# A change to a kernel

A Trainium2 kernel in Tile. Each change is traced through the code before it is run; then its result is given, and at the end why.

## The inputs

From the reference program:

~~~python
D_MODEL = 1024
BATCH = 1
SEQ = 256
DEPTH = 2
REL_BUCKETS = 32
REL_MAX_EXACT = 16
REL_MAX_DIST = 128
ATTN_HEADS = 8
GLA_HEADS = 4
GLA_DK = 64
GLA_DV = 128
GLA_RANK = 16
GLA_TAU = 16.0
GLA_CHUNK = 64
SWA_HEADS = ATTN_HEADS
SWA_KV_HEADS = 2
SWA_DH = 64
SWA_WINDOW = 128
MOBA_HEADS = ATTN_HEADS
MOBA_KV_HEADS = 2
MOBA_DH = 128
MOBA_BLOCK = 256
MOBA_TOPK = 3
MOBA_Q_CHUNK = 32
EPS = 1e-6
A_WIDTH = GLA_HEADS * GLA_DV
B_WIDTH = SWA_HEADS * SWA_DH
C_WIDTH = MOBA_HEADS * MOBA_DH
EVEN_WIDTH = A_WIDTH + B_WIDTH
EVEN_SPLITS = (GLA_HEADS * GLA_DK, GLA_HEADS * GLA_DK, A_WIDTH, GLA_RANK, A_WIDTH,
               B_WIDTH, SWA_KV_HEADS * SWA_DH, SWA_KV_HEADS * SWA_DH, B_WIDTH)
EVEN_COLS = 2832
ODD_SPLITS = (C_WIDTH, MOBA_KV_HEADS * MOBA_DH, MOBA_KV_HEADS * MOBA_DH, C_WIDTH)
ODD_COLS = 2560
N_EVEN = (DEPTH + 1) // 2
N_ODD = DEPTH // 2
PLE_DIM = 256
N_EVEN_2 = (DEPTH + 1) // 2
N_ODD_2 = DEPTH // 2
DA_HEADS = 4
DA_HEAD_DIM = 64
ROPE_THETA = 500000.0
def setup_inputs(seed=0):
    out = dict(first_inputs(seed))
    for name, value in second_inputs(seed + 1).items():
        if name != "x":
            out[name + "_2"] = value
    for name, value in third_inputs(seed + 2).items():
        if name != "x":
            out[name + "_3"] = value
    return out
def setup_inputs(seed=0):
    import zlib
    import numpy as np
    out = dict(_drawn_inputs(seed))
    spreads = {}
    factors = {'c_ln_b_2': 2.748,
     'attn_norm_g_3': 2.7,
     'mla_q_norm_g_3': 8.0,
     'mla_kv_norm_g_3': 8.0,
     'ffn_norm_g_3': 4.087,
     'final_norm_g_3': 2.979}
    for name, (base, spread) in spreads.items():
        noise = np.random.default_rng([zlib.crc32(name.encode()), seed]).standard_normal(out[name].shape)
        drawn = base * np.exp(spread * noise) if base else spread * noise
        out[name] = jnp.asarray(drawn.astype(out[name].dtype))
    for name, factor in factors.items():
        out[name] = (out[name] * factor).astype(out[name].dtype)
    return out
~~~

## The kernel

This version passes the check below. Parts that the changes do not touch are left out, as marked.

~~~python
import itertools
import math
from contextlib import ExitStack, contextmanager
import numpy as np
import concourse.bass as bass
import concourse.tile as tile
from concourse import mybir
F32 = mybir.dt.float32
F32R = mybir.dt.float32r
I32 = mybir.dt.int32
U32 = mybir.dt.uint32
AF = mybir.ActivationFunctionType
ALU = mybir.AluOpType
AX = mybir.AxisListType
PSUM = bass.MemoryType.PSUM
DRAM = bass.MemoryType.DRAM
P = 128
D = 1024
NEG = -1.0e30
FF = 2816
NE = 8
# ... lines 22 to 38 left out
    def put(name, a):
        o, w = PK_OFF[name]
        assert a.shape[1] == w, name
        pk[:a.shape[0], o:o + w] = a
# ... lines 43 to 66 left out
def expert_tiles(I):
    T = np.empty((NE, FF // P * 3 // 2, P, 2 * D), np.float32)
    for e in range(NE):
        n = 0
        for g0 in range(0, FF // P, 4):
# ... lines 72 to 80 left out
def host_layout(I):
    return {
        "moe": expert_tiles(I),
# ... lines 84 to 90 left out
        "positions_2": np.ascontiguousarray(I["positions_2"].reshape(2, P).T),
    }
def t5_bucket(n):
    n = np.maximum(n, 0)
    nf = np.maximum(n, 1).astype(np.float32)
    large = 16 + (np.log(nf / np.float32(16)) / np.float32(math.log(8.0)) * np.float32(16)).astype(np.int32)
    large = np.minimum(large, 31)
    return np.where(n < 16, n, large)
CONSTS = {
# ... lines 100 to 106 stand in the diff
for _g, _l in CONSTS.items():
    _o = 0
    for _n, _w in _l:
        C_OFF[_n] = (_g, _o, _w)
        _o += _w
    C_W[_g] = _o
def constants():
    f = np.float32
    p = np.arange(P)
    C = {g: np.zeros((P, w), f) for g, w in C_W.items()}
    def put(name, a):
        g, o, w = C_OFF[name]
        C[g][:a.shape[0], o:o + w] = a
    put("ident", np.eye(P, dtype=f))
    j = np.arange(256)
    put("caus", np.where(j[None] <= p[:, None] + 128, 0.0, NEG).astype(f))
    g = np.ones((P, 512), f)
    g[:, ::64] = 0.0
    put("gmask", g)
    s, c = p[:, None], p[None]
    put("bd", ((s <= c) & (s // 64 == c // 64)).astype(f))
    put("ones", np.ones((P, P), f))
# ... lines 129 to 134 stand in the diff
    dist = 255 - np.arange(384)
    put("bk_onehot", (t5_bucket(dist)[None] == np.arange(32)[:, None]).astype(f))
    put("bk_mask", np.broadcast_to(np.where(dist >= 0, 0.0, NEG), (8, 384)).astype(f))
    put("wmask", np.where(j[None] > p[:, None], 0.0, NEG).astype(f))
    kk = np.arange(272)
    put("m3", np.where(kk[None] <= 144 + p[:, None], 0.0, NEG).astype(f))
    pos = np.arange(272, dtype=f)
    inv = {n: np.power(f(10000.0), -np.arange(n, dtype=f) / f(n)).astype(f) for n in (32, 16)}
    d = p % 64
    ang = (pos[None] * inv[32][d % 32][:, None]).astype(f).astype(np.float64)
    put("c64", np.cos(ang).astype(f))
    put("s64", (np.where(d >= 32, -1.0, 1.0)[:, None] * np.sin(ang)).astype(f))
# ... lines 147 to 159 left out
class NextX:
# ... lines 161 to 163 left out
        s.pair = k.x_later(tag, later) if later else k.x_pair(tag, [P, 8, width])
# ... lines 165 to 171 left out
    def half(s, i, squares=True):
# ... lines 173 to 183 left out
    def squares(s, i):
        k, nc, h = s.k, s.k.nc, s.k.h
        cs = slice(512 * i, 512 * i + 512)
# ... lines 187 to 193 left out
    def end(s):
# ... lines 195 to 216 left out
class Last:
# ... lines 218 to 221 left out
    def half(s, t):
        k, nc, h = s.k, s.k.nc, s.k.h
        ssq, ms = k.ts(2), k.ts(1)
        cs = [slice(512 * i, 512 * i + 512) for i in range(2)]
# ... lines 226 to 237 left out
    def end(s):
        pass
class RouterX:
    def __init__(s, k, keep):
        s.k, s.keep = k, keep
# ... lines 243 to 248 left out
    def half(s, i, fill=lambda n: None):
# ... lines 250 to 252 left out
        ps = [k.mm([P, 2, 256]) for _ in range(2)]
# ... lines 254 to 269 left out
    def rows(s, i):
        k, nc, h = s.k, s.k.nc, s.k.h
        cs = slice(512 * i, 512 * i + 512)
# ... lines 273 to 276 left out
    def squares(s, i):
        k, nc, h = s.k, s.k.nc, s.k.h
        cs = slice(512 * i, 512 * i + 512)
# ... lines 280 to 284 left out
        s.ones, s.tris = s.keep([P, 128], F32R), s.keep([P, 128], F32R)
        nc.scalar.copy(s.ones, k.c("ones"))
        nc.gpsimd.tensor_tensor(out=s.tris, in0=k.c("trilT"), in1=k.ident, op=ALU.subtract)
    def rms_ops(s):
        k, nc = s.k, s.k.nc
        s.rR, rr = s.keep([P, 2, 2], F32R), s.keep([P, 2])
        ms = k.ts(2)
# ... lines 292 to 295 left out
        yield from k.rsqrt_ops(rr, ms, 2)
        nc.vector.tensor_copy(s.rR[:, :, 0], rr)
        yield
        nc.vector.tensor_tensor(out=s.rR[:, :, 1], in0=rr, in1=s.rR[:, :, 0].bitcast(F32), op=ALU.subtract)
        s.d = s.keep([P, 2])
        nc.vector.tensor_tensor(out=s.d, in0=s.m8[:, :, 1], in1=s.m8[:, :, 0], op=ALU.subtract)
        yield
# ... lines 303 to 310 stand in the diff
        for _ in range(4):
            between()
        for t in range(2):
            nc.vector.max(s.m8[:, t], s.lg[:, t])
        between()
        for t in range(2):
            nc.vector.max_index(ix[:, t], s.m8[:, t], s.lg[:, t])
        between()
        nc.vector.tensor_copy(ixf, ix)
        between()
        nc.vector.tensor_tensor(out=o12, in0=k.c("iota8")[:, None, None, :].to_broadcast([P, 2, 2, 8]),
                                in1=ixf[:, :, 0:2, None].to_broadcast([P, 2, 2, 8]), op=ALU.is_equal)
        between()
        nc.vector.tensor_tensor(out=s.AmR, in0=s.o1, in1=s.o2, op=ALU.add)
# ... lines 325 to 330 stand in the diff
        nc.tensor.matmul(ps[:, 1], lhsT=s.tris, rhs=s.AmR[:, 1], start=False, stop=True, skip_group_check=True)
# ... lines 332 to 372 stand in the diff
            k.nc.sync.dma_start(raw, src[:, cs])
            return raw, kp, w
        at = k.raws[k.nraw % len(k.raws)]
        if i == 0 and isinstance(at, Halves) and n + 1 not in s.early and n + 1 not in s.where:
            raw = at.both(k.nm("raw"))
# ... lines 378 to 384 stand in the diff
        k.nc.sync.dma_start(raw, src[:, cs])
        return raw, kp, w
    def ahead(s, n, pool=None):
        if n not in s.early:
# ... lines 389 to 396 stand in the diff
        while len(s.ready) < s.k.NH and s.n < len(s.todo):
            s.fetch()
        return s.ready.pop(0)
class OfTwo:
    def __init__(s, tiles, i):
        s.tiles, s.i = tiles, i
    def __getitem__(s, k):
        return s.tiles[k // 4][:, k % 4, s.i]
class InTurn:
    def __init__(s, pools):
        s.pools = list(pools)
    def tile(s, shape, dt, tag, name):
        s.pools.append(s.pools.pop(0))
        return s.pools[-1].tile(shape, dt, tag="one", name=name)
    def keep(s):
        s.pools.pop()
# ... lines 413 to 415 left out
    def tile(s, shape, dt, tag, name):
        if s.n % 2 == 0:
            s.t = s.make(name)
        s.n += 1
        return s.t[:, :D] if s.n % 2 else s.t[:, D:]
# ... lines 421 to 426 left out
class K:
    UE = 1024
    def __init__(s, ctx, tc, A):
        s.tc, s.nc, s.A = tc, tc.nc, A
# ... lines 431 to 435 left out
        s.wr, s.wh, s.wl = s.halves(pool("wr", s.NR // 2)), pool("wh", s.NH), pool("wl", s.NH)
# ... lines 437 to 458 left out
        return Halves(lambda name: pool.tile([P, 2 * D], F32, tag="raw", name=name))
# ... lines 460 to 463 left out
    def phase(s, name, b8=0, b4=0, b2=0, b1=0, raw=0, hl=0, ring=None, ps=(("mm", 4), ("acc", 2), ("fil", 2)), extra=()):
        with ExitStack() as st:
            pool = lambda nm, bufs, **kw: st.enter_context(
                s.tc.tile_pool(name=f"{name}_{nm}", bufs=bufs, reuse_waits="tile", **kw))
# ... lines 468 to 485 left out
    def in_order(s):
        bb = s.nc.cur_bb
        ins = bb.bb.instructions
        last = ins[-1] if len(ins) else None
        yield
        assert s.nc.cur_bb is bb
        at = 0
        if last is not None:
            at = next(k for k in reversed(range(len(ins))) if ins[k] is last) + 1
        if s.chain[0] is not bb:
            s.chain = (bb, {})
        for i in ins[at:]:
            if i.engine in (mybir.EngineType.PE, mybir.EngineType.DVE, mybir.EngineType.Activation):
                prev = s.chain[1].get(i.engine)
                if prev is not None:
                    s.tc.add_manual_dep(i, prev, mybir.DependencyInfo(mybir.DependencyClass.NoSync, mybir.DependencyReason.DATA),
# ... lines 502 to 506 left out
    def c(s, name):
        g, o, w = C_OFF[name]
        return s.ct[g][:, o:o + w]
# ... lines 510 to 517 left out
    def nm(s, b):
        s.n += 1
        return f"{b}{s.n}"
    def t8(s, shape, dt=F32):
        return s.b8.tile(shape, dt, tag="b8", name=s.nm("b8_"))
    def t4(s, shape, dt=F32):
        return s.b4.tile(shape, dt, tag="b4", name=s.nm("b4_"))
    def t2(s, shape, dt=F32):
        if s.b2 is None:
            return s.t4(shape, dt)
        return s.b2.tile(shape, dt, tag="b2", name=s.nm("b2_"))
    def t1(s, shape, dt=F32):
        return s.one.tile(shape, dt, name=s.nm("one_"))
    def t1p(s, shape, dt=F32):
        return s.b1.tile(shape, dt, tag="b1", name=s.nm("b1_"))
    def ts(s, n=8, dt=F32):
        return s.sm.tile([P, n], dt, tag="sm", name=s.nm("sm_"))
    def ps(s, tag, shape=(P, 512)):
        return s.psp[tag].tile(list(shape), F32, tag=tag, name=s.nm(tag))
    def mm(s, shape=(P, 512)):
        return s.ps("mm", shape)
    def acc(s, shape=(P, 512)):
        return s.ps("acc", shape)
    def x_later(s, tag, n):
        ts = [s.xp.tile([P, 8 * 272], F32R, tag=f"{tag}{q}", name=s.nm(f"{tag}{q}_")) for q in "hl"]
        return tuple(t[:, n:n + 2048].rearrange("p (a b) -> p a b", a=8) for t in ts)
    def x_pair(s, tag, shape):
        return tuple(s.xp.tile(shape, F32R, tag=f"{tag}{q}", name=s.nm(f"{tag}{q}_")) for q in "hl")
    def load(s, srcs, kper, n, raw=None):
        m = kper * n
        if raw is None:
            raw = s.raws[s.nraw % len(s.raws)].tile([P, s.UE], F32, tag="raw", name=s.nm("raw"))
            s.nraw += 1
        v, o = raw[:, :m].rearrange("p (k n) -> p k n", k=kper), 0
        for src in srcs if isinstance(srcs, tuple) else (srcs,):
            w = src.shape[1]
# ... lines 554 to 560 stand in the diff
            i = s.nhl % len(s.his)
            s.nhl += 1
            hi = s.his[i].tile([P, s.UE], F32R, tag="hi", name=s.nm("hi"))
            lo = s.los[i].tile([P, s.UE], F32R, tag="lo", name=s.nm("lo"))
        else:
            hi, lo = to
        if pad:
# ... lines 568 to 574 stand in the diff
        return v(hi), v(lo)
    def pieces(s, W, k0, kc, c0, n):
        kper = max(1, min(kc, s.UE // n))
        return [(k, W[(k0 + k) * P:(k0 + min(k + kper, kc)) * P, c0:c0 + n], min(kper, kc - k)) for k in range(0, kc, kper)]
    def units(s, W, k0, kc, c0, n, pre=()):
        for part in s.parts(W, k0, kc, c0, n, pre):
            yield from part
    def parts(s, W, k0, kc, c0, n, pre=()):
        for i, (k, src, kp) in enumerate(s.pieces(W, k0, kc, c0, n)):
            raw = pre[i] if i < len(pre) else s.load(src, kp, n)
            hi, lo = s.split(*raw)
            yield [(k + j, hi[:, j], lo[:, j]) for j in range(kp)]
    def mm3(s, out, lh, ll, rh, rl, start, stop, skip=False):
        nc = s.nc
        nc.tensor.matmul(out, lhsT=lh, rhs=rh, start=start, stop=False, skip_group_check=skip)
        nc.tensor.matmul(out, lhsT=ll, rhs=rh, start=False, stop=False, skip_group_check=skip)
        nc.tensor.matmul(out, lhsT=lh, rhs=rl, start=False, stop=stop, skip_group_check=skip)
# ... lines 592 to 608 left out
        for k, hi, lo in s.units(W, 0, kc, c0, n):
# ... lines 610 to 613 left out
        for _ in s.rsqrt_ops(y, ms, n, rows):
# ... lines 615 to 620 left out
        nc.vector.tensor_scalar(ti, ms.bitcast(I32), 1, None, op0=ALU.logical_shift_right)
# ... lines 622 to 625 left out
        for _ in range(3):
# ... lines 627 to 640 left out
    def split_ps(s, hi, lo, ps, scale):
        nc = s.nc
        if scale is None:
            nc.scalar.copy(hi, ps)
            nc.vector.tensor_tensor(out=lo, in0=ps, in1=hi.bitcast(F32), op=ALU.subtract)
        else:
            nc.scalar.activation(hi, ps, AF.Copy, scale=scale)
            nc.vector.scalar_tensor_tensor(lo, ps, scale, hi.bitcast(F32), op0=ALU.mult, op1=ALU.subtract)
# ... lines 649 to 654 left out
        ps = s.mm([P, 2, P])
# ... lines 656 to 658 left out
            nc.tensor.matmul(ps[:, t], lhsT=s.c("ones"), rhs=dg[:, t], start=(t == 0), stop=True, skip_group_check=True)
# ... lines 660 to 668 left out
        for nb in range(2):
# ... lines 670 to 681 left out
    def probs(s, q, k, add, heads, init, st, ns=(128, 256)):
        nc = s.nc
        mx, neg, sm = st
        E = [s.t2([P, 2, n]) for n in ns]
        c0 = 2 * heads[0]
        ps = [s.mm([P, sum(ns)]) for _ in heads]
# ... lines 688 to 712 left out
    def ahead(s, n, first, second, depth=2):
        got = [first(i) for i in range(min(depth, n))]
# ... lines 715 to 718 left out
    def attend(s, q, k, v, add, init, st, O, meta=None):
        nc = s.nc
        m = 0 if meta is None else 16
        def first(j):
            E = s.probs(q, k, add, (2 * j, 2 * j + 1), init, st, (128 + m, 256 + m))
            if m:
                for t in range(2):
                    nc.gpsimd.tensor_copy(meta[:, t, 2 * j:2 * j + 2], E[t][:, :, :m])
            return E
        def second(j, E):
            PT = [s.probs_T(E[0][:, i, m:], E[1][:, i, m:], i) for i in range(2)]
            for i in range(2):
                h = 2 * j + i
                nc.tensor.matmul(O[0][:, h], lhsT=PT[i][:, 0], rhs=v(h, 0), start=(h == 0), stop=False, skip_group_check=True)
                nc.tensor.matmul(O[1][:, h], lhsT=PT[i][:, 1], rhs=v(h, 0), start=(h == 0), stop=False, skip_group_check=True)
                nc.tensor.matmul(O[1][:, h], lhsT=PT[i][:, 2], rhs=v(h, 1), start=False, stop=False, skip_group_check=True)
# ... lines 735 to 737 left out
    def head_norm(s, ops, gate=None, rg=None):
# ... lines 739 to 770 left out
        ps = s.mm()
# ... lines 772 to 795 left out
    def even(s):
        nc, A = s.nc, s.A
        h = s.h
        W = A["w_in_even"][0]
        X = s.x.pair
        ad = s.mm()
        ag = [s.acc(), s.acc()]
        for k, hi, lo in s.units(W, 0, 8, 1024, 528):
# ... lines 804 to 835 left out
        nc.scalar.activation(az, az, AF.Exp, scale=-1.0)
# ... lines 837 to 846 left out
        nc.scalar.activation(eb, bsf, AF.Exp, scale=1.0 / 16)
        nc.scalar.activation(enb, bsf, AF.Exp, scale=-1.0 / 16)
        dlf = dl.rearrange("p a b -> p (a b)")
        nc.scalar.activation(dlf, dlf, AF.Exp, scale=1.0 / 16)
# ... lines 851 to 903 left out
        ops = []
# ... lines 905 to 928 left out
        half = lambda h_: slice(h_ % 2 * 64, h_ % 2 * 64 + 64)
# ... lines 930 to 937 left out
        _, neg, sm = st
# ... lines 939 to 955 left out
    def odd(s):
        nc, A = s.nc, s.A
        h = s.h
        W = A["w_in_odd"][0]
        X, r = s.x.pair, s.x.r
        kps, vp = s.mm([P, 2, 256]), s.acc([P, 2, 256])
        for k, hi, lo in s.units(W, 0, 8, 1024, 512):
# ... lines 963 to 978 left out
        def first(j):
            return s.probs(lambda h_, t: qT[:, h_, t * P:(t + 1) * P], lambda h_, n: kT[:, h_ // 4, :n],
                           lambda h_, t: s.Bm[:, h_, 128 * (1 - t):], (2 * j, 2 * j + 1), lambda h_, t: -3.0e38, st)
        def second(j, E):
            nc.vector.reciprocal(rs[:, 4 * j:4 * j + 4], st[2][:, 4 * j:4 * j + 4])
            for t in range(2):
                for i in range(2):
                    c = 4 * j + 2 * t + i
                    if t == 0:
                        nc.scalar.activation(E[t][:, i], E[t][:, i], AF.Copy, scale=rs[:, c:c + 1])
                    else:
                        nc.vector.tensor_scalar(E[t][:, i], E[t][:, i], rs[:, c:c + 1], None, op0=ALU.mult)
            PT = [s.probs_T(E[0][:, i], E[1][:, i], i) for i in range(2)]
            o = s.acc([P, 2, 256])
            for i in range(2):
                vv = lambda c: cv[:, c, j // 2 * 128:j // 2 * 128 + 128]
                nc.tensor.matmul(o[:, i], lhsT=vv(0), rhs=PT[i][:, 0:2], start=(i == 0), stop=False, skip_group_check=True)
                nc.tensor.matmul(o[:, i, 128:], lhsT=vv(1), rhs=PT[i][:, 2], start=False, stop=True, skip_group_check=True)
            nc.scalar.activation(oT[:, 2 * j:2 * j + 2], o, AF.Copy, scale=0.5)
# ... lines 998 to 1017 left out
        nblocks = FF // P
        groups = [(0, 2)] + [(g, 4) for g in range(2, nblocks, 4)]
        def second(g0, nblk, hp):
            end = g0 + nblk == nblocks
            us = s.units(w2, g0, nblk, 0, D)
            for group in ([list(us)] if end else [[u] for u in us]):
                for a in range(2):
                    for b in range(2):
                        t, nb = (a, b) if nx.rows else (b, a)
                        cs = slice(nb * 512, (nb + 1) * 512)
                        for k, hi, lo in group:
                            s.mm3(o[t][nb], hp[0][:, k, t * P:(t + 1) * P], hp[1][:, k, t * P:(t + 1) * P],
                                  hi[:, cs], lo[:, cs], g0 + k == 0, g0 + k == nblocks - 1)
                        if end:
                            nc.vector.scalar_tensor_tensor(h[:, t, cs], o[t][nb], x.r[:, t:t + 1], h[:, t, cs], op0=ALU.mult, op1=ALU.add)
                    if end:
                        nx.half(a)
        for g0, nblk in groups:
# ... lines 1036 to 1058 left out
    def ple_pre(s, i, pT, pp, tag, nbs=(0, 1)):
        for nb in nbs:
# ... lines 1061 to 1063 left out
    def halve(s, pp, nb, o, ts=(0, 1)):
        for t in ts:
            s.nc.scalar.activation(pp[:, t, nb * 512:(nb + 1) * 512], o[t], AF.Copy, scale=0.5)
    def ple(s, i, x, pp, nx, pre=((), ()), tags=("acc", "acc")):
        nc, A = s.nc, s.A
# ... lines 1069 to 1071 left out
        for nb in range(2):
# ... lines 1073 to 1088 left out
        ang, k, t, sn, cs = (s.t1([P, 16]) for _ in range(5))
# ... lines 1090 to 1093 left out
        rest = 2 * math.pi
# ... lines 1095 to 1100 left out
        nc.scalar.activation(t, ang, AF.Sin, scale=0.5)
# ... lines 1102 to 1104 left out
    def c0(s):
        nc, A = s.nc, s.A
        h = s.h
        W = A["a_w_in_2"][0]
        s.first_x(s.p("ln_mix0"), "final_gain")
        X, r = s.x.pair, s.x.r
        sn, cs = s.trig()
        lam, la, sub8 = s.ts(2), s.t1([P, 1]), s.t1([P, 1])
        lt = s.t2([P, 64])
        lp = s.p_of_phase("lam")
# ... lines 1115 to 1124 left out
            o = [s.ps(("acc", "fil")[i]) for _ in range(2)]
# ... lines 1126 to 1154 left out
        ops = [s.acc([P, 4, 128]), s.acc([P, 4, 128])]
        st = s.stats(8)
        rs = s.t1([P, 16])
        half = lambda m: slice(m % 2 * 64, m % 2 * 64 + 64)
        def first(hh):
            return s.probs(lambda m, t: qT[half(m), m // 2, t * P:(t + 1) * P], lambda m, n: kT[half(m), m // 2, :n],
                           lambda m, t: s.c("caus")[:, 128 * (1 - t):], (2 * hh, 2 * hh + 1), lambda m, t: -3.0e38, st)
        def second(hh, E):
            r4 = rs[:, 4 * hh:4 * hh + 4]
            nc.vector.reciprocal(r4, st[2][:, 4 * hh:4 * hh + 4])
            nc.vector.tensor_scalar(r4[:, 1:4:2], r4[:, 1:4:2], la, None, op0=ALU.mult)
            for t in range(2):
                e1, e2 = E[t][:, 0], E[t][:, 1]
                nc.scalar.activation(e2, e2, AF.Copy, scale=r4[:, 2 * t + 1:2 * t + 2])
                nc.vector.scalar_tensor_tensor(e1, e1, r4[:, 2 * t:2 * t + 1], e2, op0=ALU.mult, op1=ALU.subtract)
            PT = s.probs_T(E[0][:, 0], E[1][:, 0], hh)
            vv = lambda c: v[:, c, hh * P:(hh + 1) * P]
            nc.tensor.matmul(ops[0][:, hh], lhsT=PT[:, 0], rhs=vv(0), start=(hh == 0), stop=True, skip_group_check=True)
            nc.tensor.matmul(ops[1][:, hh], lhsT=PT[:, 1], rhs=vv(0), start=(hh == 0), stop=False, skip_group_check=True)
            nc.tensor.matmul(ops[1][:, hh], lhsT=PT[:, 2], rhs=vv(1), start=False, stop=True, skip_group_check=True)
# ... lines 1175 to 1200 left out
    def block2a(s):
        with s.tc.tile_pool(name="b2a_pp", bufs=1) as ppp:
            pp = ppp.tile([P, 2, D], F32, name="pp")
# ... lines 1204 to 1212 left out
    def block2b(s):
        with ExitStack() as st:
            pool = lambda nm, bufs, **kw: st.enter_context(s.tc.tile_pool(name="b2b_" + nm, bufs=bufs, **kw))
            ring, kp = s.halves(pool("xr", 5)), pool("pp", 1)
            b4 = [pool(f"b4{i}", 1, reuse_waits="tile") for i in range(4)]
            xw, xt = pool("xw", 1), pool("xt", 1)
            keep = lambda shape, dt=F32: kp.tile(shape, dt, name=s.nm("keep"))
            pq = InTurn([pool("pq", 1, reuse_waits="tile")])
            ps = [pool(f"ps{i}", 1, space=PSUM, reuse_waits="tile") for i in range(8)]
            with s.phase("gm", b8=2, b2=2, ring=(ring, 10), ps=dict(mm=InTurn(ps[:4]), acc=InTurn(ps[4:6]), fil=InTurn(ps[6:]))):
                s.b4 = InTurn(b4)
                s.consts("cm", kp)
                nc = s.nc
                nc.gpsimd.memset(keep([P, 72]), 0.0)
                t = xt.tile([P, 4, 256], F32R, tag="raw", name=s.nm("pT"))
                pT = s.ple_in(1, (t[:, 0:2], t[:, 2:4]))
                units, rest, pp = s.gm(pT, pq, keep, xw.tile([P, 8, 128], F32, tag="raw", name=s.nm("wst")))
# ... lines 1230 to 1239 stand in the diff
                s.x3()
                s.b4 = InTurn(b4[1:])
                s.ple(1, nx, pp, s.x, pre, ("acc", "ab"))
    def ple_fill(s, i, pT, tags, out, w0):
        w = [s.split(*s.load(s.A["ple_proj_2"][i][:, nb * 512:(nb + 1) * 512], 2, 512),
                     to=None if nb else [w0[:, q] for q in range(2)]) for nb in range(2)]
        yield
        for nb, (hi, lo) in enumerate(w):
            o = [s.ps(tags[nb]) for _ in range(2)]
            out.append(o)
# ... lines 1250 to 1253 left out
    def gm(s, pT, pq, keep, wst):
        nc, A = s.nc, s.A
        h = s.h
        s.first_x(s.p("ln_mix1"))
        X, r = s.x.pair, s.x.r
        W = A["c_w_in_2"][0]
# ... lines 1260 to 1262 left out
            o = [s.ps(("acc", "fil")[pn % 2]) for _ in range(2)]
# ... lines 1264 to 1272 left out
                nc.gpsimd.tensor_tensor(out=wst, in0=wst, in1=s.c("trilT")[:, None, :].to_broadcast([P, 8, 128]), op=ALU.mult)
# ... lines 1274 to 1301 left out
        units = Units(s)
        for n in range(4, 7):
            units.ahead(n, s.b4)
        sums = []
# ... lines 1306 to 1309 left out
        for nb in range(2):
# ... lines 1311 to 1319 left out
            if nb == 0:
                x.half(0)
# ... lines 1322 to 1324 left out
            with s.in_order():
                units.fetch()
                units.fetch()
                x.half(1, fill)
                x.squares(1)
                x.rows(1)
                x.route(fill)
# ... lines 1332 to 1338 stand in the diff
    def moe(s, units, ring, rest):
        nc, A, tc = s.nc, s.A, s.tc
        x = s.x
        s.experts(units, rest)
        w = A["ple_gate_2"][1]
        raws, s.raws = s.raws, [s.wr]
# ... lines 1345 to 1352 stand in the diff
        nx.half(0)
# ... lines 1354 to 1367 stand in the diff
                cs = slice((j + c) * P, (j + c + 1) * P)
# ... lines 1369 to 1376 stand in the diff
                nc.tensor.transpose(ps[:, t * P:(t + 1) * P], G[:, t, i].bitcast(F32), s.ident)
            for t in range(2):
                nc.tensor.matmul(ps[:, 256:258], lhsT=G[:, t, i], rhs=x.rR[:, t], start=(t == 0), stop=(t == 1), skip_group_check=True)
# ... lines 1380 to 1386 stand in the diff
        after = []
        def piece():
            for a in [a for a in after if a[0] == 0]:
                after.remove(a)
                a[1]()
            for a in after:
# ... lines 1393 to 1411 stand in the diff
            cs = slice(nb * 512, (nb + 1) * 512)
# ... lines 1413 to 1419 stand in the diff
                g.y.extend(s.acc() for _ in range(2))
            us = [units.take() for _ in range(2)] if end else None
            for u in range(1 if end else g.n):
# ... lines 1423 to 1432 stand in the diff
                            s.split_ps(Yp[0][:, 0], Yp[0][:, 1], g.y[nb], None)
                        if last:
                            put()
                        else:
                            after.append([4 * nb + 1, put])
                        for t in range(2):
                            after.append([0 if last else 4 * nb + 3 + t, lambda nb=nb, t=t, Yp=Yp: scatter(g, nb, t, Yp[0])])
                if u in hooks:
                    hooks[u]()
                piece()
# ... lines 1443 to 1459 stand in the diff
                            for _ in x.rms:
                                pass
                        units.fetch()
                        todo[1]()
# ... lines 1464 to 1506 stand in the diff
        with s.in_order():
            work(rest)
    def rope_T(s, ps, ct, st, perm, out, scale=1.0):
        nc = s.nc
        m, n = ps.shape[1], ps.shape[2]
        a, b = s.t2([P, m, n]), s.t2([P, m, n])
        bc = lambda x: x[:, None, :].to_broadcast([P, m, n])
        nc.vector.scalar_tensor_tensor(b, ps, scale, bc(st), op0=ALU.mult, op1=ALU.mult)
        nc.vector.scalar_tensor_tensor(a, ps, scale, bc(ct), op0=ALU.mult, op1=ALU.mult)
# ... lines 1516 to 1518 left out
    def rope_tok(s, e, x, c, sn, outs=None):
        rows, g, half = x.shape[0], x.shape[1], x.shape[2] // 2
# ... lines 1521 to 1556 left out
        nc, A = s.nc, s.A
        s.x = s.next_x(s.p("attn_norm"), "final_norm_2", width=272, off=16)
        X = s.x.pair
# ... lines 1560 to 1572 left out
    def mix3(s):
        nc, A = s.nc, s.A
        h = s.h
        s.consts("c3")
        W = A["w_in_3"][0]
# ... lines 1578 to 1585 left out
        X, r = s.x.pair, s.x.r
# ... lines 1587 to 1667 left out
        o = [[s.ps(tg, [P, 384]) for _ in range(2)] for tg in ("acc", "fil")]
# ... lines 1669 to 1685 left out
        (_, hi, lo), = s.units(A["w_ukv_3"][0], 0, 1, 0, 1024)
# ... lines 1687 to 1739 left out
        half = lambda h_: slice(h_ % 2 * 64, h_ % 2 * 64 + 64)
# ... lines 1741 to 1756 left out
    I = {k: np.asarray(v) for k, v in inputs.items()}
# ... lines 1758 to 1763 left out
    arrays, A = {}, {}
# ... lines 1765 to 1767 left out
        A[name] = nc.dram_tensor(f"in_{name}_dram", a.shape, mybir.dt.from_np(a.dtype), kind="ExternalInput").ap()
# ... lines 1769 to 1773 left out
~~~

## The check

Each version is built for the chip and then run in the instruction-level simulator with its race detector on. The run must end, and the outputs must be finite and agree with the reference within bounds. A version can fail by a data race, a semaphore race, a deadlock, NaN or inf, wrong values, a read of memory that it has not written, or a refusal by the build. The simulator fills memory that was never written with NaN and refuses most reads of bytes that still belong to an earlier tile. Tile gives a tile its slot at its first write; tiles of one tag take their slots in the order in which the code first writes them, while other ready work may be reordered; a deadlock over slots is found when the kernel is built. The race detector takes semaphore waits and drains, with what follows from them, as order. Queue order serves between TensorE's matmuls and transposes, except in the row-tile case below; on another engine it does not order a compute instruction's write after an earlier compute instruction's read, whatever the distance. It also counts as data races, when nothing orders them, two engines on one PSUM bank and 32-partition quadrant, reads included; two matmuls from different row tiles of one tiling mode into one bank and quadrant; and two Pool instructions in which different Q7 cores both read or both write the same 16 partitions, the cores being counted from each operand's start partition. A wait on an engine's compute instruction covers its earlier compute instructions. Most reads of SBUF or PSUM bytes last written under another tensor's name are refused, padding included.

## Change 1, to the kernel above

~~~diff
--- before.py
+++ after.py
@@ -100,7 +100,7 @@
     "ck": [("ident", 128), ("caus", 256), ("ones", 128), ("invf", 8)],
     "ce": [("gmask", 512), ("bd", 128), ("swap64", 128)],
     "cr": [("bk_onehot", 384), ("bk_mask", 384), ("wmask", 256)],
-    "cm": [("trilT", 128), ("iota128", 128), ("iota8", 8)],
+    "cm": [("trilT", 128), ("iota128", 128), ("iota8", 8), ("iota64", 128), ("fold", 64), ("rank", 8)],
     "c3": [("m3", 272), ("c64", 272), ("s64", 272), ("swap32", 128), ("tq", 288), ("sel", 128), ("hm", 8)],
 }
 C_OFF, C_W = {}, {}
@@ -129,6 +129,9 @@
     invf = (f(500000.0) ** (-np.arange(0, 16, 2, dtype=f) / f(16))).astype(f)
     put("invf", np.broadcast_to(invf, (P, 8)))
     put("iota128", np.broadcast_to(1 + np.arange(P, dtype=f), (P, P)))
+    put("iota64", np.broadcast_to(1 + np.arange(P, dtype=f) % 64, (P, P)))
+    put("fold", (s % 64 == np.arange(64)[None]).astype(f))
+    put("rank", np.broadcast_to(np.where(np.arange(8) < 2, 8192 - 1024 * np.arange(8), 1024 - np.arange(8) / 16).astype(f), (P, 8)))
     put("iota8", np.broadcast_to(np.arange(8, dtype=f), (P, 8)))
     put("swap64", (c == (s + 64) % 128).astype(f))
     put("trilT", (s <= c).astype(f))
@@ -303,8 +306,10 @@
         nc.vector.scalar_tensor_tensor(s.d, s.d, 0.5, rr, op0=ALU.mult, op1=ALU.mult)
     def route(s, fill):
         k, nc, keep = s.k, s.k.nc, s.keep
-        s.m8, ix, ixf = keep([P, 2, 8]), keep([P, 2, 8], U32), keep([P, 2, 8])
-        o12, s.AmR, s.pos = keep([P, 2, 2, 8]), keep([P, 2, 8], F32R), keep([P, 2, 8])
+        s.m8, ix, s.ixf = keep([P, 2, 8]), keep([P, 2, 8], U32), keep([P, 2, 8])
+        ixf = s.ixf
+        s.o12, s.AmR, s.pos = keep([P, 2, 2, 8]), keep([P, 2, 8], F32R), keep([P, 2, 8])
+        o12 = s.o12
         s.o1, s.o2 = o12[:, :, 0], o12[:, :, 1]
         s.rms = s.rms_ops()
         between = lambda: next(s.rms, None)
@@ -325,6 +330,9 @@
         between()
         between()
         fill(3)
+        s.slots()
+    def slots(s):
+        k, nc = s.k, s.k.nc
         ps = k.mm([P, 2, 8])
         nc.tensor.matmul(ps[:, 0], lhsT=s.tris, rhs=s.AmR[:, 0], start=True, stop=True, skip_group_check=True)
         nc.tensor.matmul(ps[:, 1], lhsT=s.ones, rhs=s.AmR[:, 0], start=False, stop=False, skip_group_check=True)
@@ -332,41 +340,65 @@
         nc.vector.scalar_tensor_tensor(s.pos, ps, 1.0, s.AmR.bitcast(F32), op0=ALU.add, op1=ALU.mult)
     def gates(s):
         k, nc = s.k, s.k.nc
-        s.gt = s.keep([P, 2, 8])
-        th, g1, g2 = k.ts(2), k.ts(2), k.ts(2)
+        s.gt, s.g12 = s.keep([P, 2, 8]), s.keep([P, 2, 2])
+        th = k.ts(2)
         nc.scalar.activation(th, s.d, AF.Tanh)
-        nc.vector.tensor_scalar(g1, th, -0.5, 0.5, op0=ALU.mult, op1=ALU.add)
-        nc.vector.tensor_scalar(g2, th, 0.5, 0.5, op0=ALU.mult, op1=ALU.add)
-        for t in range(2):
-            nc.vector.tensor_scalar(s.gt[:, t], s.o1[:, t], g1[:, t:t + 1], None, op0=ALU.mult)
-            nc.vector.scalar_tensor_tensor(s.gt[:, t], s.o2[:, t], g2[:, t:t + 1], s.gt[:, t], op0=ALU.mult, op1=ALU.add)
+        for i, c in enumerate((-0.5, 0.5)):
+            nc.vector.tensor_scalar(s.g12[:, i], th, c, 0.5, op0=ALU.mult, op1=ALU.add)
+        s.shares()
+    def shares(s):
+        nc = s.k.nc
+        for t in range(2):
+            nc.vector.tensor_scalar(s.gt[:, t], s.o1[:, t], s.g12[:, 0, t:t + 1], None, op0=ALU.mult)
+            nc.vector.scalar_tensor_tensor(s.gt[:, t], s.o2[:, t], s.g12[:, 1, t:t + 1], s.gt[:, t], op0=ALU.mult, op1=ALU.add)
+    def counts(s):
+        pc = s.k.mm([P, 8])
+        for t in range(2):
+            s.k.nc.tensor.matmul(pc, lhsT=s.ones, rhs=s.AmR[:, t], start=(t == 0), stop=(t == 1))
+        return pc
+    def order(s):
+        k, nc = s.k, s.k.nc
+        s.ci, s.ix = s.keep([P, 1], I32), s.keep([P, 8], U32)
+        key, top, by = k.ts(8), k.ts(8), k.ts(8)
+        nc.vector.tensor_tensor(out=key, in0=k.c("rank"), in1=s.counts(), op=ALU.subtract)
+        nc.vector.max(top, key)
+        nc.vector.max_index(s.ix, top, key)
+        nc.vector.tensor_copy(by, s.ix)
+        nc.vector.tensor_tensor(out=s.o12, in0=by[:, None, None, :].to_broadcast([P, 2, 2, 8]),
+                                in1=s.ixf[:, :, 0:2, None].to_broadcast([P, 2, 2, 8]), op=ALU.is_equal)
+        nc.vector.tensor_tensor(out=s.AmR, in0=s.o1, in1=s.o2, op=ALU.add)
+        s.shares()
     def count(s):
         k, nc = s.k, s.k.nc
-        s.ci, cf, pc = s.keep([P, 1], I32), s.keep([P, 1]), k.mm([P, 8])
-        for t in range(2):
-            nc.tensor.matmul(pc, lhsT=s.ones, rhs=s.AmR[:, t], start=(t == 0), stop=(t == 1))
-        nc.vector.tensor_reduce(cf, pc, axis=AX.X, op=ALU.max)
-        nc.vector.tensor_copy(s.ci, cf)
+        cf, top = k.ts(8), k.ts(1)
+        nc.vector.tensor_scalar(cf, s.counts(), -128.0, None, op0=ALU.add)
+        nc.vector.tensor_scalar(cf[:, 2:4], cf[:, 2:4], 64.0, None, op0=ALU.add)
+        nc.vector.tensor_reduce(top, cf, axis=AX.X, op=ALU.max)
+        nc.vector.tensor_scalar(top, top, 0.0, None, op0=ALU.max)
+        nc.vector.tensor_copy(s.ci, top)
+    def experts(s):
+        s.of = [0, 1] + [s.k.nc.values_load(s.ix[0:1, c:c + 1].bitcast(I32), engines=[mybir.EngineType.SP], min_val=0, max_val=NE - 1)
+                         for c in range(2, NE)]
+PAIRS = ((0, 1), (2, 4), (5, 6), (3, 7))
+NARROW = (2, 3)
+GROUPS = [(g, min(4, FF // P - g)) for g in range(0, FF // P, 4)]
+TURNS = [(pair, i, g, n) for pair in PAIRS
+         for i, (g, n) in [(i, g) for g in GROUPS[:-2] for i in range(2)] + [(i, g) for i in range(2) for g in GROUPS[-2:]]]
 class Units:
     def __init__(s, k):
-        T = k.A["moe"]
         s.k, s.early, s.where, s.n, s.loaded, s.ready = k, {}, {}, 0, 0, []
         s.todo = []
         todo2 = []
-        for e in range(NE):
-            u = 0
-            for g0 in range(0, FF // P, 4):
-                n = min(4, FF // P - g0)
-                for i in range(2 * n):
-                    s.todo.append((T[e, u + i // 2], i % 2, 8 // n, n * P, i % n * (8 // n)))
-                u += n
-                s.todo += todo2
-                todo2 = [(T[e, u + i // 2], i % 2, 1, D, g0 + i) for i in range(n)]
-                u += n // 2
+        for pair, i, g0, n in TURNS:
+            c, u = pair[i], g0 // 4 * 6
+            s.todo += [(c, u + j // 2, j % 2, 8 // n, n * P, j % n * (8 // n)) for j in range(2 * n)]
+            s.todo += todo2
+            todo2 = [(c, u + n + j // 2, j % 2, 1, D, g0 + j) for j in range(n)]
         s.todo += todo2
     def load(s, n, pool=None):
-        src, i, kp, w, _ = s.todo[n]
+        c, u, i, kp, w, _ = s.todo[n]
         k, cs = s.k, slice(i * D, i * D + D)
+        src = k.A["moe"][c if c < 2 else k.x.of[c], u]
         s.loaded = max(s.loaded, n + 1)
         if pool is not None:
             raw = pool.tile([P, D], F32, tag="raw", name=k.nm("raw"))
@@ -378,7 +410,7 @@
             k.nc.sync.dma_start(raw, src)
             k.nraw += 2
             s.loaded = max(s.loaded, n + 2)
-            s.early[n + 1] = (raw[:, D:], *s.todo[n + 1][2:4])
+            s.early[n + 1] = (raw[:, D:], *s.todo[n + 1][3:5])
             return raw[:, :D], kp, w
         raw = at.tile([P, D], F32, tag="raw", name=k.nm("raw"))
         k.nraw += 1
@@ -389,8 +421,10 @@
             s.early[n] = s.load(n, pool)
     def fetch(s):
         if s.n < len(s.todo):
-            hi, lo = s.k.split(*(s.early.pop(s.n, None) or s.load(s.n, s.where.get(s.n))))
-            _, _, kp, _, c = s.todo[s.n]
+            k = s.k
+            hi, lo = k.split(*(s.early.pop(s.n, None) or s.load(s.n, s.where.get(s.n))),
+                             sub=k.nc.gpsimd if s.n % 8 == 7 else k.nc.vector)
+            *_, kp, _, c = s.todo[s.n]
             s.ready.append([(c + j, hi[:, j], lo[:, j]) for j in range(kp)])
             s.n += 1
     def take(s):
@@ -554,7 +588,7 @@
             s.nc.sync.dma_start(v[:, :, o:o + w], src.rearrange("(k p) n -> p k n", p=P))
             o += w
         return raw, kper, n
-    def split(s, raw, kper, n, pad=0, to=None):
+    def split(s, raw, kper, n, pad=0, to=None, sub=None):
         nc = s.nc
         m = kper * n
         if to is None:
@@ -568,7 +602,7 @@
             nc.gpsimd.memset(hi[:, m:m + pad].bitcast(F32), 0.0)
             nc.gpsimd.memset(lo[:, m:m + pad].bitcast(F32), 0.0)
         nc.scalar.copy(hi[:, :m], raw[:, :m])
-        nc.vector.tensor_tensor(out=lo[:, :m], in0=raw[:, :m], in1=hi[:, :m].bitcast(F32), op=ALU.subtract)
+        (sub or nc.vector).tensor_tensor(out=lo[:, :m], in0=raw[:, :m], in1=hi[:, :m].bitcast(F32), op=ALU.subtract)
         if pad:
             return hi[:, :m + pad], lo[:, :m + pad]
         v = lambda t: t[:, :m].rearrange("p (k n) -> p k n", k=kper)
@@ -1230,10 +1264,10 @@
                 at = s.nraw % len(s.raws)
                 sp = s.spare()
                 raws = s.raws[at:] + s.raws[:at] + [sp] * 4 + [xw, xt]
-            with s.phase("moe", b1=3, ps=dict(mm=InTurn(ps[:2]), ab=InTurn(ps[2:6]), acc=InTurn(ps[6:])), extra=(("bx", 4),)):
+            with s.phase("moe", b1=3, ps=dict(mm=InTurn(ps[:2]), ab=InTurn(ps[2:4]), acc=InTurn(ps[4:])), extra=(("bx", 4),)):
                 s.raws = raws
-                s.sh, s.hp, s.yp = [InTurn([b4[i]]) for i in (0, 1, 3)]
-                units.where = {units.loaded + len(raws) + i: p for i, p in enumerate((s.yp, InTurn(b4[2:3])))}
+                s.sh, s.hp, s.lp, s.yp = [InTurn([b]) for b in b4]
+                units.where = {units.loaded + len(raws) + i: p for i, p in enumerate((s.yp, s.lp))}
                 s.b4 = InTurn(b4)
                 nx, pre = s.moe(units, ring, rest)
                 s.b4 = InTurn(b4)
@@ -1332,7 +1366,7 @@
                 for _ in fills:
                     pass
         pp = pq.tile([P, 2, D], F32, tag="pp", name=s.nm("pp"))
-        rest = [lambda nb=nb, t=t: s.halve(pp, nb, sums[nb], (t,)) for nb in range(2) for t in range(2)] + [x.count]
+        rest = [lambda nb=nb, t=t: s.halve(pp, nb, sums[nb], (t,)) for nb in range(2) for t in range(2)] + [x.order, x.slots, x.count, x.experts]
         units.ahead(3)
         units.ahead(7, s.b4)
         return units, rest, pp
@@ -1345,8 +1379,9 @@
         pre = [[s.load(src, kp, 512) for _, src, kp in s.pieces(w, 0, 8, nb * 512, 512)] for nb in range(2)]
         cnt = nc.values_load(x.ci[0:1, 0:1], min_val=0, max_val=256)
         s.raws = [ring]
-        with tc.If(cnt > P):
+        with tc.If(cnt > 0):
             nc.vector.tensor_scalar(x.pos, x.pos, -128.0, None, op0=ALU.add)
+            nc.vector.tensor_scalar(x.pos[:, :, 2:4], x.pos[:, :, 2:4], 64.0, None, op0=ALU.add)
             s.experts(Units(s))
         s.raws = raws
         nx = s.next_x(s.p("ln_ple1"), tag="Y")
@@ -1354,14 +1389,21 @@
         nx.half(1)
         nx.end()
         return nx, pre
-    def gather(s, e):
+    def gather(s, pair, narrow):
         nc, x = s.nc, s.x
         G, GT = s.t1p([P, 2, 2, P], F32R), s.t1p([P, 2, 256], F32R)
-        X = [[s.bx.tile([P, 4, 2, P], F32R, tag="bx", name=s.nm("bx")) for _ in range(2)] for _ in range(2)]
+        bx = lambda shape: s.bx.tile(shape, F32R, tag="bx", name=s.nm("bx"))
+        half = [c in narrow for c in pair]
+        if any(half):
+            X = [[bx([P, 8, P]) for _ in range(1 if half[i] else 2)] for i in range(2)]
+            ops = X
+        else:
+            X = [[bx([P, 4, 2, P]) for _ in range(2)] for _ in range(2)]
+            ops = [[OfTwo(X[q], i) for q in range(2)] for i in range(2)]
         def onehots():
             for t in range(2):
-                nc.vector.tensor_tensor(out=G[:, t], in0=s.c("iota128")[:, None, :].to_broadcast([P, 2, P]),
-                                        in1=x.pos[:, t, e:e + 2, None].to_broadcast([P, 2, P]), op=ALU.is_equal)
+                for i, c in enumerate(pair):
+                    nc.vector.tensor_scalar(G[:, t, i], s.c("iota64" if half[i] else "iota128"), x.pos[:, t, c:c + 1], None, op0=ALU.is_equal)
         def chunks(j):
             ps = s.mm([P, 2, 256])
             for c in range(2):
@@ -1369,8 +1411,16 @@
                 for n, (t, q) in enumerate(((0, 0), (1, 0), (0, 1), (1, 1))):
                     nc.tensor.matmul(ps[:, c], lhsT=x.N[q][:, t, cs], rhs=G[:, t].rearrange("p i n -> p (i n)"),
                                      start=(c == 0 and n == 0), stop=(n == 3), skip_group_check=True)
-            hi, lo = (X[q][j // 4][:, j % 4:j % 4 + 2].rearrange("p k i n -> p k (i n)") for q in range(2))
-            s.split_ps(hi, lo, ps, None)
+            if not any(half):
+                hi, lo = (X[q][j // 4][:, j % 4:j % 4 + 2].rearrange("p k i n -> p k (i n)") for q in range(2))
+                s.split_ps(hi, lo, ps, None)
+                return
+            for i in range(2):
+                if half[i]:
+                    hi, lo = (X[i][0][:, j:j + 2, 64 * q:64 * q + 64] for q in range(2))
+                else:
+                    hi, lo = (X[i][q][:, j:j + 2] for q in range(2))
+                s.split_ps(hi, lo, ps[:, :, P * i:P * i + hi.shape[2]], None)
         def slots(i):
             ps, r = s.mm([P, 258]), s.ts(1)
             for t in range(2):
@@ -1380,7 +1430,7 @@
             nc.vector.tensor_reduce(r, ps[:, 256:258], axis=AX.X, op=ALU.add)
             nc.scalar.copy(GT[:, i], ps[:, :256])
             return r, GT[:, i]
-        return [onehots] + [lambda j=j: chunks(j) for j in range(0, 8, 2)], [[OfTwo(X[q], i) for q in range(2)] for i in range(2)], slots
+        return [onehots] + [lambda j=j: chunks(j) for j in range(0, 8, 2)], ops, slots
     def experts(s, units, rest=None):
         nc, h, x = s.nc, s.h, s.x
         nblocks = FF // P
@@ -1393,19 +1443,39 @@
                 a[0] -= 1
         class Group:
             pass
+        def prods(g, out, x, hi, lo, start, stop):
+            if len(x) == 1:
+                nc.tensor.matmul(out, lhsT=x[0], rhs=hi, start=start, stop=False)
+                nc.tensor.matmul(out, lhsT=x[0], rhs=lo, start=False, stop=stop)
+            else:
+                s.mm3(out, *x, hi, lo, start, stop)
         def first(g, X, out, hooks):
             n = g.n * P
             for u in range(g.n):
                 for k, hi, lo in units.take():
-                    s.mm3(out[:, :n], X[0][k], X[1][k], hi, lo, k == 0, k == 7)
+                    prods(g, out[:, :n], [x[k] if isinstance(x, OfTwo) else x[:, k] for x in X], hi, lo, k == 0, k == 7)
                 if u in hooks:
                     hooks[u]()
                 piece()
         def turn(g, last=False):
+            if g.narrow:
+                ps, n = s.mm([P, 2, 4, 64]), g.n
+                for q in range(2):
+                    for c in range(n):
+                        nc.tensor.matmul(ps[:, q, c], lhsT=g.sh[:, q, c * P:(c + 1) * P], rhs=s.c("fold"),
+                                         start=(q == 0 and c == 0), stop=True, skip_group_check=True)
+                hp = s.hp.tile([P, 4, 2, 64], F32R, tag="hp", name=s.nm("hp"))
+                g.hp = [hp.rearrange("p c q n -> p c (q n)")]
+                sl, hd = (g.sh[:, q, :n * 64].rearrange("p (c n) -> p c n", n=64) for q in range(2))
+                nc.scalar.activation(sl, ps[:, 0, :n], AF.Silu)
+                nc.vector.tensor_tensor(out=hd, in0=ps[:, 1, :n], in1=sl, op=ALU.mult)
+                nc.scalar.copy(hp[:, :n, 0], hd)
+                nc.vector.tensor_tensor(out=hp[:, :n, 1], in0=hd, in1=hp[:, :n, 0].bitcast(F32), op=ALU.subtract)
+                return
             ps = s.mm([P, 4, 128])
             for c in range(g.n):
                 nc.tensor.transpose(ps[:, c], g.hd[:, c * P:(c + 1) * P], s.ident)
-            hp = (s.yp if last else s.hp).tile([P, 2, 4, 128], F32R, tag="hp", name=s.nm("hp"))
+            hp = (s.lp if last else s.hp).tile([P, 2, 4, 128], F32R, tag="hp", name=s.nm("hp"))
             g.hp = [hp[:, q] for q in range(2)]
             s.split_ps(g.hp[0][:, :g.n], g.hp[1][:, :g.n], ps[:, :g.n], None)
         def scatter(g, nb, t, Yp):
@@ -1413,7 +1483,7 @@
             ps = s.mm()
             for q in range(2):
                 nc.tensor.matmul(ps, lhsT=g.GT[:, t * P:(t + 1) * P], rhs=Yp[:, q], start=(q == 0), stop=(q == 1))
-            nc.vector.scalar_tensor_tensor(h[:, t, cs], ps, x.gt[:, t, g.e:g.e + 1], h[:, t, cs], op0=ALU.mult, op1=ALU.add)
+            nc.vector.scalar_tensor_tensor(h[:, t, cs], ps, x.gt[:, t, g.c:g.c + 1], h[:, t, cs], op0=ALU.mult, op1=ALU.add)
         def second(g, hooks):
             end = g.g0 + g.n == nblocks
             if g.g0 == 0:
@@ -1423,10 +1493,10 @@
                 group = us[0] + us[1] if end else units.take()
                 for nb in range(2):
                     for k, hi, lo in group:
-                        s.mm3(g.y[nb], g.hp[0][:, k - g.g0], g.hp[1][:, k - g.g0], hi[:, nb * 512:(nb + 1) * 512],
-                              lo[:, nb * 512:(nb + 1) * 512], k == 0, k == nblocks - 1)
+                        cs = slice(nb * 512, (nb + 1) * 512)
+                        prods(g, g.y[nb], [a[:, k - g.g0] for a in g.hp], hi[:, cs], lo[:, cs], k == 0, k == nblocks - 1)
                     if end:
-                        last = g.e + 1 == NE
+                        last = g.c == PAIRS[-1][1]
                         Yp = []
                         def put(nb=nb, Yp=Yp):
                             Yp.append(((s.sh, s.hp)[nb] if last else s.yp).tile([P, 2, 512], F32R, tag="yp", name=s.nm("yp")))
@@ -1443,17 +1513,23 @@
         def silu(g):
             n = g.n * P
             g.sh = s.sh.tile([P, 2, 512], F32, tag="sh", name=s.nm("sh"))
-            nc.scalar.activation(g.sh[:, 0, :n], g.a[:, :n], AF.Silu, scale=g.r)
+            nc.scalar.activation(g.sh[:, 0, :n], g.a[:, :n], AF.Copy if g.narrow else AF.Silu, scale=g.r)
         def hidden(g):
             n = g.n * P
             g.hd = g.sh[:, 1]
-            nc.vector.scalar_tensor_tensor(g.hd[:, :n], g.b[:, :n], g.r, g.sh[:, 0, :n], op0=ALU.mult, op1=ALU.mult)
+            if g.narrow:
+                nc.scalar.activation(g.hd[:, :n], g.b[:, :n], AF.Copy, scale=g.r)
+            else:
+                nc.vector.scalar_tensor_tensor(g.hd[:, :n], g.b[:, :n], g.r, g.sh[:, 0, :n], op0=ALU.mult, op1=ALU.mult)
+        narrow = () if rest is None else NARROW
         def work(rest):
-            prev, nxt = None, s.gather(0)
-            for e in range(NE):
-                if e % 2 == 0:
+            prev, nxt = None, s.gather(PAIRS[0], narrow)
+            late = rest or [lambda: None] * 8
+            for at, (pair, i, g0, n) in enumerate(TURNS):
+                if i + g0 == 0:
                     todo, X, slots = nxt
-                    if e == 0:
+                    y, got = [[], []], [[], []]
+                    if at == 0:
                         todo[0]()
                         if rest is not None:
                             nc.scalar.activation(s.ts(1), x.ssq[:, 0:1], AF.Silu)
@@ -1464,43 +1540,41 @@
                         todo[2]()
                         if rest is not None:
                             x.gates()
-                y, got = [], []
-                for g0 in range(0, nblocks, 4):
-                    g = Group()
-                    g.e, g.g0, g.n, g.y = e, g0, min(4, nblocks - g0), y
-                    end = g0 + g.n == nblocks
-                    hooks = {}
-                    if prev is not None:
-                        hooks[0] = lambda g=prev: turn(g)
-                    if g0 == 0 and e == 0:
-                        late = rest or [lambda: None] * 5
-                        hooks = {0: todo[3], 1: lambda: (todo[4](), late[2]()), 2: lambda: (late[3](), got.extend(slots(0)))}
-                    elif g0 == 0:
-                        hooks[1] = lambda: got.extend(slots(e % 2))
-                    if end and e % 2 == 1 and e + 1 < NE:
-                        nxt = s.gather(e + 1)
-                        hooks[1] = nxt[0][0]
-                    g.a = s.ps("ab")
-                    if g0 == 4 and e == 0:
-                        hooks = {0: late[0], 1: late[1], 2: hooks[0]}
-                    first(g, X[e % 2], g.a, hooks)
-                    g.r, g.GT = got
-                    begin = e + g0 == 0
-                    if not begin:
-                        silu(g)
-                    g.b = s.ps("ab")
-                    first(g, X[e % 2], g.b, {1: lambda g=g: silu(g)} if begin else {})
-                    hidden(g)
-                    hooks = {}
-                    if end and e + 1 == NE:
-                        hooks[1] = lambda g=g: turn(g, True)
-                    elif end and e % 2 == 1:
-                        hooks = dict(enumerate(nxt[0][1:]))
-                    if g0 == 4 and e == 0:
-                        hooks[1] = late[4]
-                    if prev is not None:
-                        second(prev, hooks)
-                    prev = g
+                g = Group()
+                g.c, g.g0, g.n, g.y = pair[i], g0, n, y[i]
+                g.narrow = g.c in narrow
+                end = g0 + n == nblocks and i == 1
+                give = lambda i=i: got[i].extend(slots(i))
+                hooks = {}
+                if prev is not None:
+                    hooks[0] = lambda g=prev: turn(g)
+                if at == 0:
+                    hooks = {0: todo[3], 1: lambda: (todo[4](), late[2]()), 2: lambda: (late[3](), give())}
+                elif at == 1:
+                    hooks = {0: late[0], 1: lambda: (late[1](), give()), 2: hooks[0]}
+                elif g0 == 0:
+                    hooks[1] = give
+                if end and pair != PAIRS[-1]:
+                    nxt = s.gather(PAIRS[PAIRS.index(pair) + 1], narrow)
+                    hooks[1] = nxt[0][0]
+                g.a = s.ps("ab")
+                first(g, X[i], g.a, hooks)
+                g.r, g.GT = got[i]
+                if at:
+                    silu(g)
+                g.b = s.ps("ab")
+                first(g, X[i], g.b, {} if at else {1: lambda g=g: silu(g)})
+                hidden(g)
+                hooks = {}
+                if end and pair == PAIRS[-1]:
+                    hooks[1] = lambda g=g: turn(g, True)
+                elif end:
+                    hooks = dict(enumerate(nxt[0][1:]))
+                if 2 <= at <= 5:
+                    hooks[1] = late[2 + at]
+                if prev is not None:
+                    second(prev, hooks)
+                prev = g
             second(prev, {})
             while after:
                 piece()
~~~

### Trace

1. Diff in order.
- `CONSTS["cm"]` gains iota64, fold and rank, 200 floats (800 B) per partition.
- `route` keeps `s.ixf` and `s.o12`; the `pos` matmuls move to `slots`.
- `gates` splits off `shares`, with `s.g12`; `counts`, `order` and `experts` are new and `count` is rewritten.
- `TURNS` interleaves two experts; `Units` uses `(c, u, i, kp, w, c0)`; the DRAM index may be a register.
- `split` gains `sub`; every eighth unit subtracts on Pool.
- PSUM: ab `ps[2:4]`, acc `ps[4:]`; pool `lp` takes `b4[2]`.
- `rest` grows to eight entries; the If becomes `cnt > 0`.
- `gather`, `first`, `turn`, `second` and `work` gain narrow forms with 64 slots.

2. Do the new constants sort correctly? `rank` is 8192, 7168, then 1024 - c/16. Counts are at most 256, so keys 0 and 1 lie in 7936..8192 and 6912..7168 and stay first. The others lie at most at 1024 and differ by sixteenths, so there are no ties and all are exact in fp32. `max` gives descending keys: slots 2 and 3 hold the least loaded of experts 2..7. `max_index` gives the expert of each slot.

3. Is anything from before `order` in expert order and read after it? `o12`, `AmR`, `gt` and `pos` are rewritten: `order` at turn 2 (`late[4]`), `slots` at 3, `count` at 4, `experts` at 5. Pair (0, 1) is read meanwhile, and slots 0 and 1 are the same in both orders. The next `onehots` is at turn 11, when `pos` is in slot order. `late` has eight entries, and `late[2 + at]` reaches index 7. Each runs at `u == 1` of `second(prev)`, where prev is one of turns 1..4, all with n = 4, so each hook fires.

4. Does a load need `x.of` too early? A pair has 2 * 66 = 132 units, so c >= 2 begins at unit 132. Turn 5 ends near unit 68, plus NH fetched ahead, and a DMA is created only in `load`. The SP registers exist by then. `ix` is written by `max_index` and read as `[0:1, c:c+1]`, which is in bounds.

5. Does unit order match consumption? `todo` holds 2n first units of a turn, then n second units of the turn before. `work` takes n for a, n for b, then `second(prev)`. For (20, 2): u = 30, tiles 30, 31 and 32, filling 33. The early tuple `[3:5]` is kp, w, and `*_, kp, _, c` takes index 3 and index 5. They agree.

6. Can PSUM slots deadlock? ab now has two banks. At turn 1, `g.a` takes ps[2], whose reader `silu` of turn 0 precedes it in code; `g.b` takes ps[3] after `hidden`. acc: `y[0]` takes ps[4], ps[5] in turn 1 and `y[1]` takes ps[6], ps[7] in turn 2. Sums from the earlier phase are freed by `late[2]`, `late[3]` in turn 0 and `late[0]`, `late[1]` in turn 1; all four are read before `y[1]`. Which sum lies in which bank is set in left-out lines. Previously ab reached ps[4] in the second turn before `late[0]` ran, and y took ps[6], so the sums released first were those in ps[4]; the new order suits that.

7. Does a later pair wait on `y`? Old `y[1]` is finished by `second` in the next pair's turn 0, with puts after 1 and 5 pieces. Turn 1 has eight pieces before its `second`, and `y[1]` is asked for only in turn 2. Closed.

8. Are the one-slot SBUF pools safe? `sh` of turn k is written in `silu`, after the first pass whose hook 0 (2 at turn 1) ran `turn(prev)`. `hp` is written in that turn after the previous `second` ended. The last turn's `hp` goes to `lp`, while `sh` and `hp` become Yp only when their readers are done. `yp`: put at 1, scatters at 3 and 4, put at 5. Counting the piece in `second` itself, nine pieces occur between the end of expert 3 and the final `second`. No cycle appears.

9. G and GT in three b1 slots: G0, GT0, G1 at turn 11, then GT1 after G0's last read at turn 1, then G2 after GT0's scatters. The bx tag holds four 1024-float tiles; a narrow pair needs three, and chunks follow the last `first`. Closed. For the `sm` tag, two `r` stay live per pair and `order` adds three short tiles; its depth is left out, and `th`, `g1`, `g2` were three live before.

10. Is narrow arithmetic right? `iota64` makes columns n and n + 64 of G equal. X holds hi in 0..63 and lo in 64..127, so two products give hi·W and lo·W rows. `r` is the same in both rows, since each comes from the same G column. `fold` is [128, 64] and adds rows n and n + 64; `ps` is [P, 2, 4, 64], one bank. Only q = 0, c = 0 starts; the Trainium skill's PSUM page states that a matmul without the flag overwrites where the bit is clear, so the other columns are fresh. Silu follows the fold, as it must. `hp` again stacks hi and lo, and GT with doubled rows sums the two in `scatter`. For n = 2 only two chunks are written and read.

11. Overflow: `count` yields max(count - 128, narrow - 64, 0). In the If, `pos` falls by 128, or by 64 for slots 2 and 3, and `narrow` is empty. With 512 assignments slot 3 holds at most 102, so position 38 at most. Unassigned rows go to -128 or -64 and match nothing. Correct.

12. Pool subtraction: both inputs and the output are SBUF at partition 0, written through ACT's `hi` and the DMA's `raw`, and Tile adds the waits. Of the memory spaces, the Trainium skill's GPSIMD page forbids only PSUM. All cores stay on their own partitions, so the Pool race rule is not met.

13. DVE operands: key reads one PSUM input; `hd` reads one PSUM and one SBUF; G uses a pointer scalar. All start at partition 0. `sl` overwrites `sh` after the fold matmuls on another engine, and Tile tracks that write after read.

14. `values_load` now sits inside `in_order`, which asserts an unchanged block. The earlier call was outside. Whether the range arguments make a new block is not shown, so it stays a residual risk. The growth of about 1 KiB cannot be summed against a total.

15. Weighing: no certain fault is found. The riskiest new access is the register-indexed weight DMA; the 132-unit distance before its first use and `ix`'s write in `order` close it. The forecast is a pass, with residual risk in the build (register loads, space).

Verdict before the run: it passes the check (chance of passing: 72 in 100).

### Result

The version passed the check.

## Why change 1 passed

A near version deadlocked:

~~~text
DeadlockException: Deadlock detected!
Tile hp2844_13537 (needed by I-13538, InstTensorCopy from kernel.py::678) is waiting for a slot of tag 'one' of pool 'b2b_b43' (bufs=1); all of that tag's slots are held by yp2839_13519.
Tile mm2848_13560 (needed by I-13561, InstMatmult from kernel.py::1485) is waiting for a slot of tag 'one' of pool 'b2b_ps0' (bufs=1); all of that tag's slots are held by mm2843_13534.
Tile raw2861_13607 (needed by I-13608, InstDMACopy from kernel.py::588) is waiting for a slot of tag 'raw' of pool 'wr' (bufs=4); all of that tag's slots are held by raw2840_13522, raw2855_13598, raw2857_13601, raw2859_13604.
[cut]
~~~

From that version to this one:

~~~diff
--- before.py
+++ after.py
@@ -1267,6 +1267,6 @@
             with s.phase("moe", b1=3, ps=dict(mm=InTurn(ps[:2]), ab=InTurn(ps[2:4]), acc=InTurn(ps[4:])), extra=(("bx", 4),)):
                 s.raws = raws
-                s.sh, s.hp, s.yp = [InTurn([b4[i]]) for i in (0, 1, 3)]
-                units.where = {units.loaded + len(raws) + i: p for i, p in enumerate((s.yp, InTurn(b4[2:3])))}
+                s.sh, s.hp, s.lp, s.yp = [InTurn([b]) for b in b4]
+                units.where = {units.loaded + len(raws) + i: p for i, p in enumerate((s.yp, s.lp))}
                 s.b4 = InTurn(b4)
                 nx, pre = s.moe(units, ring, rest)
@@ -1476,5 +1476,5 @@
             for c in range(g.n):
                 nc.tensor.transpose(ps[:, c], g.hd[:, c * P:(c + 1) * P], s.ident)
-            hp = (s.yp if last else s.hp).tile([P, 2, 4, 128], F32R, tag="hp", name=s.nm("hp"))
+            hp = (s.lp if last else s.hp).tile([P, 2, 4, 128], F32R, tag="hp", name=s.nm("hp"))
             g.hp = [hp[:, q] for q in range(2)]
             s.split_ps(g.hp[0][:, :g.n], g.hp[1][:, :g.n], ps[:, :g.n], None)
~~~

The tightest place is the last turn. `hooks[1] = lambda g=g: turn(g, True)` runs inside `second(prev, hooks)`, when the finished expert of slot 3 may still own `yp`. That expert ends one turn earlier; its counters are put 1, scatters 3 and 4, put 5, scatters 7 and 8. Its own `piece()` counts once, and the last turn's two passes of `g.n = 2` count four more. In the following `second`, the piece at `u == 0` runs the second put, filling `yp`. At `u == 1` the hook runs before any piece, so both scatters of that half are still ahead in the code.

The near version wrote `hp` into `s.yp`, which has one slot. The message fits: `hp2844_13537` waits for `b2b_b43`, held by `yp2839_13519`. That the holder is this second put is likely, from the count. Its readers come later in the code, and the code's `in_order` chains PE, DVE and Activation. The wait on `wr` likely follows from this one; that on `b2b_ps0`, a scatter's, is part of the cycle, since `mm2843_13534` is read by the waiting copy.

Here `(s.lp if last else s.hp)` uses `b4[2]`, whose other printed uses up to that turn are early raw units (`units.where` and the `units.ahead` calls on `s.b4`), long since read. The deciding rule, from the message and the stated slot rule: a `bufs=1` slot needs its holder's readers first.

On a chip. No chip run of this version is shown, and a pass in the simulator leaves that open.

The trace in hindsight. Step 8 decided it: "The last turn's `hp` goes to `lp`" names the needed separation. Its nine pieces recount correctly: one, then four, then four. It did not place the hook among them; the hook comes after six, with two scatters outstanding, so with the hook there and two `mm` banks a slot other than that of `yp` was necessary, which the step leaves unsaid. Step 4 is off by two: the two second units of turn 11 come after the first units of turn 12 in `todo`, so `c >= 2` begins at unit 130, not 132, and step 15 repeats the figure; the conclusion stands, since turn 5 ends near unit 68. Step 15 ranked the register-indexed DMA as riskiest, while the near run points to the `yp` slot. Steps 6 and 9 leaned on left-out lines, for where the sums lie and the `sm` depth, and step 14 on something not shown, whether `values_load` inside `in_order` makes a new block. The result settles these for the build and simulator, along with the space doubt.

To carry over. When a reordering brings the end of one expert closer to a hook that borrows a one-slot pool, count the deferred puts and scatters piece by piece up to that hook, and check that the borrowed slot's last reader is already in the code.
